# A change to a kernel

A Trainium2 kernel in raw Bass. Each change is traced through the code before it is run; then its result is given, and at the end why.

## The inputs

From the reference program:

~~~python
D_MODEL = 1024
BATCH = 1
SEQ = 256
DEPTH = 1
HEAD_DIM = 64
DIL_GROUPS = ((128, 1), (512, 4), (2048, 16))
N_DIL_GROUPS = 3
DIL_HEADS = 4
MOBA_HEADS = 8
MOBA_BLOCK = 256
MOBA_TOPK = 3
MOBA_Q_CHUNK = 16
N_SELF_HEADS = N_DIL_GROUPS * DIL_HEADS + MOBA_HEADS
REL_BUCKETS = 32
REL_MAX_DIST = 2048
N_MEM = 256
CROSS_HEADS = 4
CROSS_HEAD_DIM = 128
PEER_HEADS = 8
PEER_N_KEYS = 128
PEER_N_EXPERTS = PEER_N_KEYS * PEER_N_KEYS
PEER_KEY_DIM = 256
PEER_TOPK = 16
PEER_TOKEN_CHUNK = 128
RMS_EPS = 1e-6
NEG_INF = -1e30
DIL_WIDTH = N_DIL_GROUPS * 3 * DIL_HEADS * HEAD_DIM
MOBA_WIDTH = 3 * MOBA_HEADS * HEAD_DIM
GATE_WIDTH = 2 * D_MODEL
IN_COLS = DIL_WIDTH + MOBA_WIDTH + GATE_WIDTH
kernel_name = 'hybrid_dilated_moba_peer_layer'
_drawn_inputs = setup_inputs
def setup_inputs(seed: int = 0) -> dict:
    key = jax.random.key(seed)
    ks = jax.random.split(key, 20)
    f32 = jnp.float32
    D = D_MODEL
    def nrm(k, shape, scale):
        return jax.random.normal(k, shape, f32) * scale
    def gain(k, shape):
        return 1.0 + 0.05 * jax.random.normal(k, shape, f32)
    wa = DIL_HEADS * HEAD_DIM
    wb = MOBA_HEADS * HEAD_DIM
    wc = CROSS_HEADS * CROSS_HEAD_DIM
    return {
        'x': nrm(ks[0], (BATCH, SEQ, D), 1.0),
        'mem': nrm(ks[1], (BATCH, N_MEM, D), 1.0),
        'rel_bias': nrm(ks[2], (REL_BUCKETS, N_SELF_HEADS), 0.5),
        'g_mix': gain(ks[3], (DEPTH, D)),
        'w_in': nrm(ks[4], (DEPTH, D, IN_COLS), D ** -0.5),
        'b_gate': nrm(ks[5], (DEPTH, GATE_WIDTH), 0.02),
        'w_branch_a': nrm(ks[6], (DEPTH, wa, D), wa ** -0.5),
        'w_branch_b': nrm(ks[7], (DEPTH, wb, D), wb ** -0.5),
        'w_out': nrm(ks[8], (DEPTH, D, D), D ** -0.5),
        'g_cross': gain(ks[9], (DEPTH, D)),
        'g_mem': gain(ks[10], (DEPTH, D)),
        'w_q_cross': nrm(ks[11], (DEPTH, D, wc), D ** -0.5),
        'w_kv_cross': nrm(ks[12], (DEPTH, D, 2 * wc), D ** -0.5),
        'w_o_cross': nrm(ks[13], (DEPTH, wc, D), wc ** -0.5),
        'g_ffn': gain(ks[14], (DEPTH, D)),
        'w_q_peer': nrm(ks[15], (DEPTH, D, PEER_HEADS * PEER_KEY_DIM), D ** -0.5),
        'peer_sub_keys': nrm(ks[16], (DEPTH, 2, PEER_N_KEYS, PEER_KEY_DIM // 2), (PEER_KEY_DIM // 2) ** -0.5),
        'peer_u': nrm(ks[17], (DEPTH, PEER_N_EXPERTS, D), D ** -0.5),
        'peer_v': nrm(ks[18], (DEPTH, PEER_N_EXPERTS, D), 0.5),
        'g_final': gain(ks[19], (D,)),
    }
def setup_inputs(seed=0):
    import zlib
    import numpy as np
    out = dict(_drawn_inputs(seed))
    spreads = {}
    factors = {'b_gate': 5.849, 'g_cross': 2.932}
    for name, (base, spread) in spreads.items():
        noise = np.random.default_rng([zlib.crc32(name.encode()), seed]).standard_normal(out[name].shape)
        drawn = base * np.exp(spread * noise) if base else spread * noise
        out[name] = jnp.asarray(drawn.astype(out[name].dtype))
    for name, factor in factors.items():
        out[name] = (out[name] * factor).astype(out[name].dtype)
    return out
~~~

## The kernel

This version passes the check below. Parts that the changes do not touch are left out, as marked.

~~~python
from contextlib import ExitStack
import numpy as np
import concourse.bass as bass
from concourse import mybir
ALU = mybir.AluOpType
ACT = mybir.ActivationFunctionType
AX = mybir.AxisListType
F32 = mybir.dt.float32
# ... lines 9 to 14 stand in the diff
TILES = S // P
CHUNKS = D // P
HEAD_DIM = 64
DIL_HEADS, DIL_GROUPS = 4, 3
# ... lines 19 to 21 left out
CROSS_HEADS, CROSS_DIM = 4, 128
PEER_HEADS, PEER_KEYS, TOPK = 8, 128, 16
# ... lines 24 to 43 left out
RAW_RING = 2
SPLIT_RING = 3
RING = 8
GROUP = 2
DIAGS = 4
UNITS = TILES * PEER_HEADS
SLOTS = UNITS * TOPK
GROUPS = SLOTS // GROUP
BUFFERS = 17
SINGLES_FROM = 10
# ... lines 54 to 56 left out
BLOCKS = 20
GATHERED_KEYS = PEER_KEYS - BLOCKS
GATHERED = GATHERED_KEYS * PEER_KEYS
# ... lines 60 to 68 stand in the diff
PICK_STEPS_EARLY, PICK_STEPS_LATE = 4, 3
def over_slots(unit, first, last):
# ... lines 71 to 76 left out
ROUTED_AS = {unit: n for n, unit in enumerate([0] + list(EARLY_ROUTES) + list(LATE_ROUTES))}
# ... lines 78 to 84 left out
for unit, begun in LATE_ROUTES.items():
    for step, at in LATE_STEPS.items():
        ROUTE_AT.setdefault(begun + at, []).append((unit, step))
    RANKS_BEHIND[(begun + 1) // GROUP] = unit
    TOP_BEHIND[(begun + 5) // GROUP] = unit
    ROWS_BEHIND[(begun + 9) // GROUP] = unit
    GATES_AT[begun + 10] = unit
# ... lines 92 to 100 stand in the diff
ONEHOT_AT = {}
GATHER_GATES_BEHIND = {}
# ... lines 103 to 121 stand in the diff
OWN_PLACE = SPLIT_RING
QUERY_UNITS = PEER_HEADS - QUERIES_FIRST
QUERY_SLOTS = QUERY_UNITS * TOPK
BANKS = 4
# ... lines 126 to 129 left out
LOADED_EARLY = {"qkv2": None, "qpeer0": None, "qpeer2": None, "qpeer5": 6, "qpeer6": 7, "qpeer7": 1}
EARLY_BEHIND = {"out1": "qpeer0", "kv0": "qpeer5", "kv1": "qpeer6", "kv2": "qpeer2", "qpeer4": "qpeer7"}
# ... lines 132 to 141 stand in the diff
    for n in range(SLOTS):
        waiting = [b for b in waiting if not GIVEN_FROM.get(b, SLOTS) <= n < BACK.get(b, SLOTS)]
        b = JOINS[n] if n in JOINS else waiting.pop(0)
        waiting.append(b)
# ... lines 146 to 149 left out
BUFFER_OF_SLOT, SLOT_BEFORE = ring_order()
LAST_IN = {b: max(n for n, other in enumerate(BUFFER_OF_SLOT[:BACK.get(b, SLOTS)]) if other == b) for b in GIVEN_FROM}
# ... lines 152 to 163 left out
    before = PANEL_BEFORE.get(name, PANELS[n - SPLIT_RING if n < LAST_SPLIT else n - 1])
# ... lines 165 to 176 left out
def product_order():
    order = []
    def add(name, engine):
        order.append((name, engine))
# ... lines 181 to 225 left out
        for half in range(2):
# ... lines 227 to 250 left out
    for i in range(GROUPS):
        if i - 1 in QUERY_BEHIND:
            add(f"qpeer{QUERY_BEHIND[i - 1]}", "act")
        if i - 3 in QUERY_BEHIND:
            add(f"key_score{QUERY_BEHIND[i - 3]}", "act")
# ... lines 256 to 263 stand in the diff
            add(f"token_gates{GATHER_GATES_BEHIND[i]}", "act")
    return order
PRODUCTS = product_order()
PLACE = {name: n for n, (name, _) in enumerate(PRODUCTS)}
# ... lines 268 to 271 left out
    before = [other for other, _ in PRODUCTS[:PLACE[name]] if BANK_OF[other] == BANK_OF[name]]
# ... lines 273 to 275 left out
def taken_count(name):
    return sum(1 for other, _ in PRODUCTS[:PLACE[name] + 1] if TAKER[other] == TAKER[name])
# ... lines 278 to 283 left out
def build(nc, x_in, mem_in, rel_bias, panels, keys_in, experts, up_in, gain_cols, gain_rows, ident_in,
          onehot_in, mask_in, iota_in, count_in, out):
    with ExitStack() as ctx:
        def sb(name, shape, dt=F32):
            return ctx.enter_context(nc.sbuf_tensor(name, shape, dt))
        def sem(name):
            return ctx.enter_context(nc.semaphore(name))
# ... lines 291 to 298 left out
        late_ring = sb("late_ring", [P, 2 * SPLIT_RING + 2, 2 * D])
        with (nc.sbuf_tensor("h_hi", [P, CHUNKS, S], F32R) as h_hi,
              nc.sbuf_tensor("h_lo", [P, CHUNKS, S], F32R) as h_lo):
# ... lines 302 to 311 stand in the diff
        gains = sb("gains", [P, 48])
        half_b = sb("half_b", [P, 16])
        iota = sb("iota", [P, PAIRS])
# ... lines 315 to 326 stand in the diff
        row_sum = sb("row_sum", [P, SOFTMAXES, TILES])
        row_inv = sb("row_inv", [P, SOFTMAXES, TILES])
# ... lines 329 to 357 left out
        diag = sb("diag", [P, DIAGS, P])
# ... lines 359 to 365 left out
        def part(at, *shape):
# ... lines 367 to 407 left out
        def slot(n):
            return at_buffer(buffer_of(n))
        low_half, high_half = slice(0, P // 2), slice(P // 2, P)
        crossed = raw[:, (RAW_LOADED.index("qpeer4") + 1) % RAW_RING, 0:D]
# ... lines 412 to 427 stand in the diff
        def expert_lists(first, last):
            return by_lists[:, 1, first * TOPK:last * TOPK]
# ... lines 430 to 461 left out
        ps = ctx.enter_context(nc.psum_tensor("ps", [P, BANKS, 512], F32))
# ... lines 463 to 476 left out
        final_row_in = sem("final_row_in")
        product_ready = sem("product_ready")
        taken = {"act": sem("taken_act"), "dve": sem("taken_dve")}
# ... lines 480 to 520 left out
        slot_free = sem("slot_free")
        dots_ready = sem("dots_ready")
        acts_ready = sem("acts_ready")
        diag_ready = sem("diag_ready")
# ... lines 525 to 531 left out
        table_used = sem("table_used")
        count_in_place = sem("count_in_place")
        list_step = sem("list_step")
# ... lines 535 to 537 left out
        blocks_gated = sem("blocks_gated")
        blocks_weighed = sem("blocks_weighed")
        crossed_out = sem("crossed_out")
        crossed_summed = sem("crossed_summed")
# ... lines 542 to 555 left out
        def bank(name):
            return y[:, 0, 0:512] if name in IN_Y else ps[:, BANK_OF[name], :]
        NORM = {"mix": 0, "mem": 1, "cross": 2, "final": 3}
# ... lines 559 to 573 left out
        block = ctx.enter_context(nc.Block())
# ... lines 575 to 640 left out
        def _(pe):
            def begin(name):
                before = product_before(name)
                if before:
                    pe.wait_ge(taken[TAKER[before]], taken_count(before))
                return bank(name)
# ... lines 647 to 719 left out
                def add(weights, moving, k, first=False, last=False):
                    for blk in range(2):
                        at = k * S + blk * P
                        mm = pe.matmul(b[:, blk * S:(blk + 1) * S], weights[:, at:at + P], moving[:, k, :],
                                       start=first and blk == 0, stop=last, skip_group_check=True)
                    return mm
# ... lines 726 to 795 left out
            for branch, first_chunk, chunks in (("A", 0, 2), ("B", 2, 4)):
                for c in range(4):
# ... lines 798 to 800 left out
                    for i in range(2):
                        col = (2 * c + i) * P % width
                        for k in range(chunks):
                            at = k * width + col
# ... lines 805 to 820 left out
            def start_output(t, half):
                cols = slice(half * 512, (half + 1) * 512)
# ... lines 823 to 863 left out
            def cross_output(t):
                for j in range(2):
                    w_high, w_low = panel(f"ocross{j}")
                    dst = y[:, t, j * 512:(j + 1) * 512]
                    for k in range(CROSS_HEADS):
# ... lines 869 to 873 left out
                        cols = slice(k * 512, (k + 1) * 512)
# ... lines 875 to 887 left out
            def first_query_product():
                w_high, w_low = panel("qpeer0")
                b = begin("qpeer0_0")
                def high_part(chunks):
                    for k in chunks:
                        cols = slice(k * S, (k + 1) * S)
# ... lines 894 to 935 left out
            def use_group(t, i):
                pe.wait_ge(diag_ready, i + 1)
                for n in range(i * GROUP, (i + 1) * GROUP):
                    row = slot(n)
                    for half in range(2):
                        at = D + half * 512
                        mm = pe.matmul(y[:, t, half * 512:(half + 1) * 512], diag[:, n % DIAGS, :],
                                       row[:, at:at + 512], start=False, stop=False,
                                       skip_group_check=True)
                    mm.then_inc(slot_free, 1)
# ... lines 946 to 972 left out
            def use_pair(t, i, first):
                pe.wait_ge(diag_ready, i + 1)
                a, b = i * GROUP, i * GROUP + 1
                for half in range(2):
                    cols = slice(half * 512, (half + 1) * 512)
                    down = slice(D + half * 512, D + (half + 1) * 512)
                    for rows in (low_half, high_half):
                        straight = pe.matmul(y[rows, t, cols], diag[rows, a % DIAGS, rows], slot(a)[rows, down],
                                             start=False, stop=False, skip_group_check=True)
                    for rows, to in ((low_half, high_half), (high_half, low_half)):
                        across = pe.matmul(ps[to, half, :], diag[rows, b % DIAGS, rows], slot(b)[rows, down],
# ... lines 984 to 997 stand in the diff
                    b = begin(f"row_turn{t}_{half}")
                    for k in range(4):
                        c = 4 * half + k
                        mm = pe.transpose(b[:, k * P:(k + 1) * P], h_rows[:, t, c * P:(c + 1) * P], ident[:])
                    mm.then_inc(product_ready, 1)
# ... lines 1003 to 1016 stand in the diff
                pe.wait_ge(gate_step, max(gated_count(u) for u in range(*units)))
                pe.transpose(b[:, 0:P], expert_lists(*units), ident[:])
                pe.transpose(b[:, P:2 * P], gate_lists(*units), ident[:]).then_inc(product_ready, 1)
            def token_gates(q):
# ... lines 1021 to 1024 left out
                for j in range(CHUNK):
                    for piece in range(PIECES):
                        mm = pe.matmul(sums[:, :, j], onehots[q % 2][:, :, j],
                                       lists[:, piece, :, q % 2 * CHUNK + j], start=(piece == 0),
                                       stop=(piece == PIECES - 1))
# ... lines 1030 to 1036 stand in the diff
                    mm = pe.matmul(y[:, t, cols], in_block_acts[:, block, t * P:(t + 1) * P], down[:, cols],
                                   start=False, stop=False, skip_group_check=True)
                if t:
                    mm.then_inc(blocks_weighed if block == BLOCKS - 1 else table_used, 1)
            first_of_tile = 0
            last_unit = (UNITS - 1) * TOPK // GROUP
            for i in range(last_unit):
                t = i // (GROUPS // TILES)
                if i == 0:
                    query_product(2, 0)
                    for name in LAST_IN_CROSSED:
                        pe.wait_ge(taken[TAKER[name]], taken_count(name))
                if i == 4:
# ... lines 1050 to 1056 stand in the diff
                if i in (0, 5):
                    query_turn(2, i // 5)
# ... lines 1059 to 1063 left out
                    half_query(QUERY_BEHIND[i - 1], 1)
                if i - 3 in QUERY_BEHIND:
# ... lines 1066 to 1073 stand in the diff
                    token_gates(GATHER_GATES_BEHIND[i])
# ... lines 1075 to 1089 stand in the diff
                                   row[:, at:at + 512], start=False, stop=False, skip_group_check=True)
                    if s == TOPK - 1 and half == 0:
                        mm.then_inc(first_half_summed, 1)
                mm.then_inc(slot_free, 1)
        @block.scalar
        def _(act):
# ... lines 1096 to 1103 left out
            def split_panel(n):
# ... lines 1105 to 1109 left out
                if n >= SPLIT_RING:
                    act.wait_ge(product_ready, PLACE[place_free_behind(n)] + 1)
                nc.scalar.copy(split_parts(n)[0], raw_panel(n)).then_inc(w_hi_ready, 1)
# ... lines 1113 to 1118 left out
            def take(name):
                act.wait_ge(product_ready, PLACE[name] + 1)
                return bank(name)
            def took(instruction):
                instruction.then_inc(taken["act"], 1)
# ... lines 1124 to 1138 left out
            def turned(stage, dst, gain, first=0):
                for c in range(first, 4):
                    b = take(f"turn_{stage}{c}")
                    for k in range(2):
                        i = nc.scalar.activation(dst[:, 2 * c + k, :], b[:, k * S:(k + 1) * S], ACT.Copy,
                                                 scale=gains[:, gain + 2 * c + k:gain + 2 * c + k + 1])
# ... lines 1145 to 1165 left out
            def take_gate(j):
                pace(f"gate{j}")
                b = take(f"gate{j}")
                for k in range(2):
                    at = 2 * j + k
# ... lines 1171 to 1220 left out
            def take_queries(j):
                b = take(f"qcross{j}")
                took(nc.scalar.activation(qcT[:, 2 * j:2 * j + 2, :].rearrange("p a b -> p (a b)"), b, ACT.Copy,
                                          scale=-(CROSS_DIM ** -0.5)))
# ... lines 1225 to 1256 left out
            def rows_square(t, half):
                cols = slice(half * 512, (half + 1) * 512)
# ... lines 1259 to 1286 left out
            def weigh(u, g):
                act.wait_ge(dots_ready, u * (TOPK // GROUP) + (g + 1))
# ... lines 1289 to 1292 left out
                act.wait_ge(acts_ready, u * (TOPK // GROUP) + (g + 1))
                for s in range(g * GROUP, (g + 1) * GROUP):
                    i = nc.scalar.activation(acts[:, s:s + 1], acts[:, s:s + 1], ACT.Copy,
                                             scale=gathered_gates(u)[:, s:s + 1])
                i.then_inc(weights_ready, 1)
                act.wait_ge(weights_ready, u * (TOPK // GROUP) + (g + 1))
                if u or g * GROUP >= DIAGS - GROUP:
                    act.wait_ge(slot_free, u * TOPK + (GROUP * (g + 1) - DIAGS))
                for s in range(g * GROUP, (g + 1) * GROUP):
                    i = nc.scalar.activation(diag[:, s % DIAGS, :], ident[:], ACT.Copy, scale=acts[:, s:s + 1])
                i.then_inc(diag_ready, 1)
# ... lines 1304 to 1336 left out
            rows_root(1)
            expert_softmax(0)
# ... lines 1339 to 1349 stand in the diff
                    took(nc.scalar.copy(rowsT[:, 4 * half:4 * half + 4, t * P:(t + 1) * P],
# ... lines 1351 to 1360 stand in the diff
                nc.scalar.copy(ranked[:, 1, 1, :], ranked_i[:, 1, :]).then_inc(ranks_cast, 1)
            def cast_top(u):
                act.wait_ge(top_ready, ROUTED_AS[u] + 1)
                nc.scalar.copy(top_places[:], top_at[:]).then_inc(top_cast, 1)
                nc.scalar.activation(neg_top[:], top[:, 0:1], ACT.Copy, scale=-1.0).then_inc(top_negated, 1)
                act.wait_ge(top_negated, late_place(u))
            def cast_rows(u):
                act.wait_ge(pick_step, picked_count(u))
                nc.scalar.copy(expert_rows(u), expert_lists(u, u + 1)).then_inc(experts_ready, 1)
            def take_up(j):
                b = take(f"up{j}")
                if j % 4 == 0:
                    act.wait_ge(slot_free, LAST_IN[(14, 10, 12)[j // 4]] + 1)
                took(nc.scalar.activation(in_block_acts[:, 2 * j:2 * j + 2, :].rearrange("p a b -> p (a b)"), b,
                                          ACT.Gelu))
# ... lines 1376 to 1381 stand in the diff
            for i in range((UNITS - 1) * TOPK // GROUP):
                weigh(i // (TOPK // GROUP), i % (TOPK // GROUP))
# ... lines 1384 to 1410 left out
                if i in TAKE_UP_BEHIND:
                    take_up(TAKE_UP_BEHIND[i])
# ... lines 1413 to 1426 stand in the diff
            act.wait_ge(first_half_summed, 1)
            nc.scalar.activation(last_squares[:, 0:512], y[:, 1, 0:512], ACT.Square, scale=D ** -0.5,
                                 accum_out=half_sq[:, 0:1]).then_inc(half_sq_ready, 1)
            act.wait_ge(slot_free, UNITS * TOPK)
# ... lines 1431 to 1443 left out
        def _(dve):
            def take(name):
                dve.wait_ge(product_ready, PLACE[name] + 1)
                return bank(name)
            def took(instruction):
                instruction.then_inc(taken["dve"], 1)
            split = [0]
            def split_panel(n):
                dve.wait_ge(w_hi_ready, n + 1)
                high, low = split_parts(n)
                nc.vector.tensor_tensor(low, raw_panel(n), high.bitcast(F32), ALU.subtract).then_inc(w_lo_ready, 1)
# ... lines 1455 to 1487 left out
            nc.vector.tensor_scalar(half_b[:], gains[:, 32:48], 0.5, None, ALU.mult).then_inc(half_b_ready, 1)
# ... lines 1489 to 1647 left out
            def route_step_of(u, k):
# ... lines 1649 to 1676 left out
                elif k == 6:
# ... lines 1678 to 1681 left out
                    at = 0
# ... lines 1683 to 1775 left out
            def route_others():
# ... lines 1777 to 1796 left out
                nc.vector.tensor_scalar(neg_top[:], top[:, 0:1], -1.0, None, ALU.mult).then_inc(rest_step, 1)
# ... lines 1798 to 1809 left out
            def gate_weights(u):
                if u == 1:
                    nc.vector.tensor_copy(expert_lists(0, 1), expert_f[:])
                done = 3 * ROUTED_AS[u]
                dve.wait_ge(top_exp_ready, ROUTED_AS[u] + 1)
                nc.vector.reciprocal(top_inv[:], top_sum[:]).then_inc(gate_step, 1)
                dve.wait_ge(gate_step, done + 1)
                nc.vector.tensor_scalar(gate_lists(u, u + 1), top_exp[:], top_inv[:, 0:1], None, ALU.mult
                                        ).then_inc(gate_step, 1)
                dve.wait_ge(gate_step, done + 2)
# ... lines 1820 to 1824 left out
            def dot(n):
# ... lines 1826 to 1828 left out
                if n >= len(FIRST_BUFFERS) + 2 and not stepped and not single_before:
                    if s % GROUP:
                        dve.wait_ge(dots_ready, n // GROUP)
                    else:
                        dve.wait_ge(first_dots, n // GROUP)
                dve.wait_ge(slot_in[buffer_of(n)], landed_count(n))
                row = slot(n)[:, 0:D]
# ... lines 1836 to 1848 left out
            def lay_block_rows():
                nc.vector.tensor_scalar(block_rows,
                                        count_row[:, 0:BLOCKS].unsqueeze(2).to_broadcast([P, BLOCKS, LISTED]),
                                        float(GATHERED_KEYS), None, ALU.add).then_inc(count_step, 1)
                dve.wait_ge(count_step, 2)
            def take_lists(t):
# ... lines 1855 to 1880 stand in the diff
                elif q == 0:
                    dve.wait_ge(slot_free, LAST_IN[11] + 1)
                tokens = slice(q * CHUNK, (q + 1) * CHUNK)
                nc.vector.tensor_tensor(onehots[q % 2], counts[:],
                                        column_of[:, tokens].unsqueeze(1).to_broadcast([P, PEER_KEYS, CHUNK]),
                                        ALU.is_equal).then_inc(onehot_ready, 1)
            def listed_gates(q):
# ... lines 1888 to 1892 left out
                if k >= 2:
                    dve.wait_ge(product_ready, PLACE[f"token_gates{2 * k - 3}"] + 1)
                tokens = slice(k * LISTED, (k + 1) * LISTED)
                shape = [P, BLOCKS, LISTED]
                nc.vector.tensor_tensor(in_block, block_rows,
                                        row_of[:, tokens].unsqueeze(1).to_broadcast(shape), ALU.is_equal
                                        ).then_inc(onehot_step, 1)
                dve.wait_ge(onehot_step, k + 1)
# ... lines 1901 to 1910 stand in the diff
                dve.wait_ge(slot_free, (UNITS - 1) * TOPK + s - DIAGS + 1)
                nc.vector.tensor_scalar(diag[:, s % DIAGS, :], ident[:], acts[:, s:s + 1],
                                        gathered_gates(UNITS - 1)[:, s:s + 1], ALU.mult, ALU.mult
                                        ).then_inc(last_diag, 1)
# ... lines 1915 to 1922 left out
            def list_last_rows():
                choice_step(UNITS - 1, 0)
                for half in range(2):
                    nc.vector.tensor_scalar(last_rows_f[:, half, :], expert_lists(UNITS - 1, UNITS)[:, TOPK - HALVED:], 2.0,
                                            float(half), ALU.mult, ALU.add).then_inc(last_rows_step, 1)
# ... lines 1928 to 1938 stand in the diff
                for half in range(2):
                    cols = slice(half * 512, (half + 1) * 512)
                    nc.vector.scalar_tensor_tensor(x[:, t, cols], y[:, t, cols], rstd[:, n, t:t + 1],
                                                   g_final_row[:, cols], ALU.mult, ALU.mult
                                                   ).then_inc(final_ready, 1)
            for n in range((UNITS - 1) * TOPK):
# ... lines 1945 to 1955 left out
                if n in WEIGHTS_AT:
                    weigh_acts(WEIGHTS_AT[n])
                if n in ONEHOT_AT:
                    listed_gates(ONEHOT_AT[n])
# ... lines 1960 to 1972 stand in the diff
                                    ).then_inc(first_sq_ready, 1)
            nc.vector.tensor_tensor(gained, y[:, 1, 0:512], g_final_row[:, 0:512], ALU.mult
# ... lines 1975 to 1978 left out
            nc.vector.scalar_tensor_tensor(x[:, 1, 512:D], y[:, 1, 512:D], rstd[:, n, 1:2], g_final_row[:, 512:D],
                                           ALU.mult, ALU.mult).then_inc(final_ready, 1)
        @block.gpsimd
        def _(pool):
# ... lines 1983 to 1995 left out
            for j in range(8):
                pool.wait_ge(taken["act"], taken_count(f"gate{j}"))
                g = gate_pair(j)
                nc.gpsimd.tensor_scalar(g, g, 0.5, 0.5, ALU.mult, ALU.add).then_inc(gates_ready, 1)
            for c in range(4):
                pool.wait_ge(taken["dve"], taken_count(f"branchB{c}"))
# ... lines 2002 to 2009 left out
            for i in range(2):
                pool.wait_ge(taken["act"], taken_count(f"cross_o{i}_1"))
# ... lines 2012 to 2022 left out
            for n in range(SLOTS - HALVED):
# ... lines 2024 to 2029 left out
                if n == OWN_PLACE_OVER:
                    pool.wait_ge(product_ready, PLACE["ocross1_1"] + 1)
                if n == FIRST_BUFFERS.index(10):
                    pool.wait_ge(product_ready, PLACE["qpeer0_1"] + 1)
# ... lines 2034 to 2043 stand in the diff
                if SLOT_BEFORE[n] is not None:
                    wait_apart(pool, slot_free, SLOT_BEFORE[n] + 1)
# ... lines 2046 to 2054 left out
            for i in range(HALVED):
                n = SLOTS - HALVED + i
                wait_apart(pool, slot_free, SLOT_BEFORE[n] + 1)
# ... lines 2058 to 2086 left out
def shape_constants():
# ... lines 2088 to 2090 left out
    for at in range(LINE):
# ... lines 2092 to 2095 left out
        for head in range(SELF_HEADS):
            group = head // DIL_HEADS
# ... lines 2098 to 2101 left out
    return np.eye(P, dtype=np.float32), onehot, mask, iota, np.arange(PEER_KEYS, dtype=np.float32)[None]
# ... lines 2103 to 2105 left out
def kernel(**inputs):
# ... lines 2107 to 2119 left out
    up = a["peer_u"][0][GATHERED:].reshape(BLOCKS, P, CHUNKS, P).transpose(0, 3, 2, 1).reshape(BLOCKS, P, D)
# ... lines 2121 to 2136 left out
~~~

## The check

Each version is built for the chip and then run in the instruction-level simulator with its race detector on. The run must end, and the outputs must be finite and agree with the reference within bounds. A version can fail by a data race, a semaphore race, a deadlock, NaN or inf, wrong values, a read of memory that it has not written, or a refusal by the build. The simulator fills memory that was never written with NaN and refuses most reads of bytes that still belong to an earlier tile.

## Change 1, to the kernel above

~~~diff
--- before.py
+++ after.py
@@ -9,6 +9,7 @@
 F32R = mybir.dt.float32r
 U32 = mybir.dt.uint32
 BF16 = mybir.dt.bfloat16
+F16 = mybir.dt.float16
 P = 128
 D = 1024
 S = 256
@@ -60,9 +61,10 @@
 CHUNK = 16
 LISTED = 2 * CHUNK
 TOKEN_CHUNKS = S // CHUNK
-PIECES = 3
+PIECES = 2
 SUMS = 3
 TO_WHOLE = 1.5 * 2 ** 23
+GATE_SCALE = 2.0 ** 14
 ROUTE_STEPS = 15
 WAITING_STEPS = (2, 3, 4, 7, 8, 9, 10, 13, 14)
 RANK_STEPS_EARLY, RANK_STEPS_LATE = 9, 8
@@ -92,9 +94,14 @@
 LAST_ROWS_AT = LATE_ROUTES[UNITS - 1] + 12
 TURN_BEHIND = {7: 0, 9: 1}
 TAKE_TURN_BEHIND = {8: 0, 10: 1}
-UP_FROM = 36
-UP_BEHIND = {UP_FROM + b: b for b in range(BLOCKS)}
-TAKE_UP_BEHIND = {UP_FROM + 2 * j + 2: j for j in range(BLOCKS // 2)}
+UP_FROM, UP_TO = 36, 60
+UP_PARTS = 2
+UP_BEHIND, TAKE_UP_BEHIND = {}, {}
+for n in range(UP_PARTS * BLOCKS):
+    group = UP_FROM + n * (UP_TO - UP_FROM) // (UP_PARTS * BLOCKS)
+    UP_BEHIND.setdefault(group, []).append((n // UP_PARTS, n % UP_PARTS))
+    if n % (2 * UP_PARTS) == 2 * UP_PARTS - 1:
+        TAKE_UP_BEHIND[group + 1] = n // (2 * UP_PARTS)
 LISTS_BEHIND = {46: 0, 61: 1}
 LISTS_AT = {97: 0, 127: 1}
 COUNT_AT = 90
@@ -103,19 +110,19 @@
 TAKE_GATES_BEHIND = {}
 WEIGHTS_AT = {}
 for q in range(TOKEN_CHUNKS):
-    begun = 112 + 4 * q
+    begun = 118 + 4 * q
     ONEHOT_AT[begun] = q
     GATHER_GATES_BEHIND[(begun + 2) // GROUP] = q
     TAKE_GATES_BEHIND[(begun + 2) // GROUP + 1] = q
-    if q % 2:
-        WEIGHTS_AT[begun + 8] = q // 2
-DOWN_FROM, DOWN_TO = 92, 115
+    WEIGHTS_AT[begun + 7] = q
+DOWN_FROM, DOWN_TO = 94, 117
 DOWN_BEHIND = {}
 for b in range(BLOCKS):
     for t in range(TILES):
         group = DOWN_FROM + (TILES * b + t) * (DOWN_TO - DOWN_FROM) // (TILES * BLOCKS)
         DOWN_BEHIND.setdefault(group, []).append((b, t))
-FINISHED_BEHIND, FINISHED_AT = 117, 238
+SQUARED_BEHIND = 118
+PLAIN_LAST = 2
 PLAIN_GROUPS = (PEER_HEADS * TOPK // GROUP,)
 QUERY_BEHIND = {10: 3, 15: 4, 20: 5, 25: 6, 32: 7}
 LAST_SPLIT = PANELS.index("qpeer2")
@@ -132,10 +139,10 @@
 RAW_LOADED = [name for name in PANELS if name not in LOADED_EARLY]
 FIRST_BUFFERS = [0, 5, 8, 2, 3, 4, 9, 10, 11, 12]
 PRODUCT_BUFFER = 13
-JOINS = {22: 14, 24: 15, 58: 6, 67: 7, 79: 1, 190: 11, 196: 16}
-JOINED_BEHIND = {190: "token_gates15"}
-GIVEN_FROM = {15: 67, 14: 70, 10: 85, 11: 97, 12: 100}
-BACK = {JOINS[n]: n for n in (190, 196)}
+JOINS = {22: 14, 24: 15, 58: 6, 67: 7, 79: 1, 134: 16, 194: 11}
+JOINED_BEHIND = {134: f"up{BLOCKS // 2 - 1}", 194: f"token_gates{TOKEN_CHUNKS - 1}"}
+GIVEN_FROM = {15: 67, 14: 70, 10: 86, 11: 102, 12: 104}
+BACK = {JOINS[n]: n for n in JOINED_BEHIND}
 def ring_order():
     waiting, user = list(FIRST_BUFFERS), {}
     buffers, before = [], []
@@ -256,8 +263,9 @@
         if i in TURN_BEHIND:
             for half in range(2):
                 add(f"row_turn{TURN_BEHIND[i]}_{half}", "act")
-        if i in UP_BEHIND and UP_BEHIND[i] % 2:
-            add(f"up{UP_BEHIND[i] // 2}", "act")
+        for b, part in UP_BEHIND.get(i, ()):
+            if b % 2 and part == UP_PARTS - 1:
+                add(f"up{b // 2}", "act")
         if i in LISTS_BEHIND:
             add(f"lists{LISTS_BEHIND[i]}", "dve")
         if i in GATHER_GATES_BEHIND:
@@ -302,10 +310,9 @@
             pass
         with nc.sbuf_tensor("rowsT", [P, CHUNKS, S], F32) as rowsT:
             pass
-        gate_sums = sb("gate_sums", [P, SUMS, BLOCKS, LISTED])
-        sb("behind_sums", [P, CHUNKS * S - SUMS * LISTED * BLOCKS])
-        counts = sb("counts", [P, PEER_KEYS, CHUNK], BF16)
-        gates_even = sb("gates_even", [P, PIECES, BLOCKS, LISTED], BF16)
+        sb("in_rowsT", [P, CHUNKS * S])
+        counts = sb("counts", [P, PEER_KEYS, CHUNK], F16)
+        gates_even = sb("gates_even", [P, PIECES, BLOCKS, LISTED], F16)
         used = PEER_KEYS * CHUNK // 2 + PIECES * BLOCKS * LISTED // 2
         sb("behind_counts", [P, CHUNKS * S - used])
         ident = sb("ident", [P, P])
@@ -315,12 +322,12 @@
         keysT = sb("keysT", [P, 2, PEER_KEYS])
         with nc.sbuf_tensor("qpT", [P, 2, 2, S], F32) as qpT:
             pass
-        row_of = sb("row_of", [P, S], BF16)
-        column_of = sb("column_of", [P, S], BF16)
-        gate_piece = sb("gate_piece", [P, PIECES, S], BF16)
+        row_of = sb("row_of", [P, S], F16)
+        column_of = sb("column_of", [P, S], F16)
+        gate_piece = sb("gate_piece", [P, PIECES, S], F16)
         gate_rest = sb("gate_rest", [P, P])
         count_row = sb("count_row", [P, PEER_KEYS])
-        sb("behind_queries", [P, P])
+        sb("behind_queries", [P, 2 * P])
         work = sb("work", [P, TOPK * PAIRS])
         neg_max = sb("neg_max", [P, SOFTMAXES, TILES])
         row_max = sb("row_max", [P, SOFTMAXES, TILES])
@@ -412,16 +419,17 @@
         behind_gain = raw[:, RAW_LOADED.index("qpeer4") % RAW_RING, D:2 * D]
         behind_crossed = raw[:, (RAW_LOADED.index("qpeer4") + 1) % RAW_RING, D:2 * D]
         part_of_list = BLOCKS * LISTED // 2
-        gates_odd = behind_gain[:, 0:PIECES * part_of_list].bitcast(BF16).rearrange(
+        gates_odd = behind_gain[:, 0:PIECES * part_of_list].bitcast(F16).rearrange(
             "p (a b t) -> p a b t", a=PIECES, b=BLOCKS)
-        in_block, block_rows = (behind_crossed[:, at:at + part_of_list].bitcast(BF16).rearrange(
+        in_block, block_rows = (behind_crossed[:, at:at + part_of_list].bitcast(F16).rearrange(
             "p (b t) -> p b t", b=BLOCKS) for at in (0, part_of_list))
         given = late_ring[:, 0:2 * SPLIT_RING, :].rearrange("p a b -> p (a b)")
         products_at = LATE[PRODUCT_BUFFER - RING] * PANEL
         products = [given[:, products_at + i * D:products_at + (i + 1) * D] for i in range(2)]
         in_block_acts = given[:, 0:BLOCKS * S].rearrange("p (b t) -> p b t", b=BLOCKS)
-        onehots = [given[:, at:at + PEER_KEYS * CHUNK // 2].bitcast(BF16).rearrange("p (e t) -> p e t", e=PEER_KEYS)
+        onehots = [given[:, at:at + PEER_KEYS * CHUNK // 2].bitcast(F16).rearrange("p (e t) -> p e t", e=PEER_KEYS)
                    for at in (8 * D, 9 * D)]
+        gate_sums = given[:, 5 * D:5 * D + SUMS * CHUNK * BLOCKS].rearrange("p (s b t) -> p s b t", s=SUMS, b=BLOCKS)
         tables = [x[:, 0, :], x[:, 1, :]] + [given[:, at:at + D] for at in (6 * D, 7 * D)]
         last_squares, gained = given[:, 5 * D:6 * D], given[:, 6 * D:6 * D + 512]
         by_lists = scores.rearrange("p (u c) -> p u c", u=UNITS)
@@ -984,14 +992,22 @@
                                            start=first, stop=False, skip_group_check=True)
                 straight.then_inc(slot_free, 1)
                 across.then_inc(slot_free, 1)
-            def sum_crossed(t):
-                pe.wait_ge(crossed_out, t + 1)
-                for half in range(2):
+            def sum_crossed(t, halves):
+                for half in halves:
+                    pe.wait_ge(crossed_out, 2 * t + half + 1)
                     cols = slice(half * 512, (half + 1) * 512)
                     for rows, to in ((low_half, high_half), (high_half, low_half)):
                         mm = pe.matmul(y[to, t, cols], ident[rows, rows], crossed[rows, cols],
                                        start=False, stop=False, skip_group_check=True)
                 mm.then_inc(crossed_summed, 1)
+            def use_alone(t, n, at):
+                row = slot(n)
+                for rows, to in ((low_half, high_half), (high_half, low_half)):
+                    straight = pe.matmul(y[rows, t, 0:512], at[rows, rows], row[rows, D:D + 512],
+                                         start=False, stop=False, skip_group_check=True)
+                    across = pe.matmul(ps[to, 1, :], at[rows, rows], row[rows, D + 512:2 * D],
+                                       start=False, stop=False, skip_group_check=True)
+                return straight, across
             def row_turn(t):
                 pe.wait_ge(h_rows_ready, t + 1)
                 for half in range(2):
@@ -1003,14 +1019,16 @@
             def table(j):
                 pe.wait_ge(table_in[j % len(tables)], 16 * (j // len(tables) + 1))
                 return tables[j % len(tables)]
-            def up_product(block):
+            def up_product(block, part_of_it):
                 name = f"up{block // 2}"
-                b = bank(name) if block % 2 else begin(name)
+                b = bank(name) if block % 2 or part_of_it else begin(name)
                 up = table(block)
-                for k in range(CHUNKS):
+                chunks = CHUNKS // UP_PARTS
+                for k in range(part_of_it * chunks, (part_of_it + 1) * chunks):
                     mm = pe.matmul(b[:, block % 2 * S:(block % 2 + 1) * S], up[:, k * P:(k + 1) * P], rowsT[:, k, :],
                                    start=(k == 0), stop=(k == CHUNKS - 1))
-                mm.then_inc(product_ready if block % 2 else table_used, 1)
+                if part_of_it == UP_PARTS - 1:
+                    mm.then_inc(product_ready if block % 2 else table_used, 1)
             def turn_lists(t):
                 b = begin(f"lists{t}")
                 units = (t * PEER_HEADS, (t + 1) * PEER_HEADS)
@@ -1030,7 +1048,7 @@
                 mm.then_inc(product_ready, 1)
             def weigh_block(block, t):
                 if block == 0:
-                    pe.wait_ge(blocks_gated, TOKEN_CHUNKS // 2)
+                    pe.wait_ge(blocks_gated, TOKEN_CHUNKS)
                 down = table(BLOCKS + block)
                 for half in range(2):
                     cols = slice(half * 512, (half + 1) * 512)
@@ -1050,7 +1068,7 @@
                     query_product(2, 1)
                 if i in PLAIN_GROUPS:
                     use_group(t, i)
-                    pe.wait_ge(crossed_out, 1)
+                    pe.wait_ge(crossed_out, 2)
                     first_of_tile = i + 1
                 else:
                     use_pair(t, i, i == first_of_tile)
@@ -1066,8 +1084,8 @@
                     key_score(QUERY_BEHIND[i - 3])
                 if i in TURN_BEHIND:
                     row_turn(TURN_BEHIND[i])
-                if i in UP_BEHIND:
-                    up_product(UP_BEHIND[i])
+                for block, part_of_it in UP_BEHIND.get(i, ()):
+                    up_product(block, part_of_it)
                 if i in LISTS_BEHIND:
                     turn_lists(LISTS_BEHIND[i])
                 if i in GATHER_GATES_BEHIND:
@@ -1075,15 +1093,25 @@
                 for block, tile in DOWN_BEHIND.get(i, ()):
                     weigh_block(block, tile)
                 if i == first_of_tile + 1 and t:
-                    sum_crossed(0)
+                    sum_crossed(0, range(2))
             for g in range(SINGLES_FROM // GROUP):
-                use_pair(1, last_unit + g, False)
-            sum_crossed(1)
+                pe.wait_ge(diag_ready, last_unit + g + 1)
+                for n in range((last_unit + g) * GROUP, (last_unit + g + 1) * GROUP):
+                    straight, across = use_alone(1, n, diag[:, n % DIAGS, :])
+                    across.then_inc(slot_free, 1)
+                if g == 2:
+                    sum_crossed(1, [0])
             for s in range(SINGLES_FROM, TOPK):
                 pe.wait_ge(last_diag, s - SINGLES_FROM + 1)
                 if s >= TOPK - HALVED:
                     pe.wait_ge(last_down_in[s - (TOPK - HALVED)], 16)
                 row = slot((UNITS - 1) * TOPK + s)
+                if s < TOPK - PLAIN_LAST:
+                    straight, across = use_alone(1, (UNITS - 1) * TOPK + s, diag[:, s % DIAGS, :])
+                    across.then_inc(slot_free, 1)
+                    continue
+                if s == TOPK - 1:
+                    sum_crossed(1, [1])
                 for half in range(2):
                     at = D + half * 512
                     mm = pe.matmul(y[:, 1, half * 512:(half + 1) * 512], diag[:, s % DIAGS, :],
@@ -1339,11 +1367,11 @@
             for take_step in (take_query_tile, take_turned_query, take_scores_tile):
                 for h in range(2):
                     take_step(h, 1)
-            def take_crossed(t):
-                act.wait_ge(slot_free, (UNITS - 1) * TOPK + SINGLES_FROM if t else PEER_HEADS * TOPK)
+            def take_crossed(t, half, used):
+                act.wait_ge(slot_free, used)
                 if t:
                     act.wait_ge(crossed_summed, t)
-                nc.scalar.copy(crossed, ps[:, 0:2, :].rearrange("p a b -> p (a b)")).then_inc(crossed_out, 1)
+                nc.scalar.copy(crossed[:, half * 512:(half + 1) * 512], ps[:, half, :]).then_inc(crossed_out, 1)
             def take_row_turn(t):
                 for half in range(2):
                     b = take(f"row_turn{t}_{half}")
@@ -1351,10 +1379,12 @@
                                         b.rearrange("p (k c) -> p k c", k=4)))
             def take_gates(q):
                 b = take(f"token_gates{q}")
-                if q >= 2 * SUMS:
-                    act.wait_ge(blocks_gated, q // 2 - SUMS + 1)
-                took(nc.scalar.copy(gate_sums[:, q // 2 % SUMS, :, q % 2 * CHUNK:(q % 2 + 1) * CHUNK],
-                                    b[:, 0:CHUNK * BLOCKS].rearrange("p (b t) -> p b t", b=BLOCKS)))
+                if q == 0:
+                    act.wait_ge(slot_free, LAST_IN[12] + 1)
+                if q >= SUMS:
+                    act.wait_ge(blocks_gated, q - SUMS + 1)
+                took(nc.scalar.activation(gate_sums[:, q % SUMS], b[:, 0:CHUNK * BLOCKS].rearrange(
+                    "p (b t) -> p b t", b=BLOCKS), ACT.Copy, scale=1.0 / GATE_SCALE))
             def cast_ranks(u):
                 act.wait_ge(route_step, ranked_count(u))
                 nc.scalar.activation(ranked[:, 1, 0, :], ranked_i[:, 0, :], ACT.Copy, scale=float(PEER_KEYS))
@@ -1376,6 +1406,7 @@
             def final_squares(t):
                 nc.scalar.activation(x[:, t, :], y[:, t, :], ACT.Square,
                                      accum_out=sumsq[:, NORM["final"], t:t + 1]).then_inc(sumsq_ready, 1)
+            def final_root(t):
                 act.wait_ge(meansq_ready, NORM["final"] + t + 1)
                 nc.scalar.activation(root[:, NORM["final"], t:t + 1], meansq[:, NORM["final"], t:t + 1],
                                      ACT.Sqrt).then_inc(root_ready, 1)
@@ -1413,14 +1444,20 @@
                 if i in TAKE_GATES_BEHIND:
                     take_gates(TAKE_GATES_BEHIND[i])
                 if i == PEER_HEADS * TOPK // GROUP:
-                    take_crossed(0)
-                if i == FINISHED_BEHIND:
+                    for half in range(2):
+                        take_crossed(0, half, PEER_HEADS * TOPK)
+                if i == SQUARED_BEHIND:
                     act.wait_ge(blocks_weighed, 1)
                     final_squares(0)
             for g in range(SINGLES_FROM // GROUP):
                 weigh(UNITS - 1, g)
-            take_crossed(1)
+                if g == 0:
+                    final_root(0)
+                if g == 2:
+                    take_crossed(1, 0, (UNITS - 1) * TOPK)
             for s in range(SINGLES_FROM, TOPK):
+                if s == TOPK - 1:
+                    take_crossed(1, 1, UNITS * TOPK - PLAIN_LAST)
                 act.wait_ge(last_dot, s - SINGLES_FROM + 1)
                 nc.scalar.activation(acts[:, s:s + 1], dots[:, s:s + 1], ACT.Gelu).then_inc(last_act, 1)
             load_sqrt_table()
@@ -1855,26 +1892,19 @@
                 b = take(f"lists{t}")
                 picked, weight = b[:, 0:P], b[:, P:2 * P]
                 cols = slice(t * P, (t + 1) * P)
-                done = 6 * t
+                done = 3 * t
                 nc.vector.tensor_scalar(gate_rest[:], picked, 1.0 / PEER_KEYS, 0.5 / PEER_KEYS - 0.5, ALU.mult, ALU.add
                                         ).then_inc(list_step, 1)
-                nc.vector.tensor_copy(gate_piece[:, 0, cols], weight)
+                nc.vector.tensor_scalar(gate_piece[:, 0, cols], weight, GATE_SCALE, None, ALU.mult)
                 dve.wait_ge(list_step, done + 1)
                 nc.vector.tensor_scalar(row_of[:, cols], gate_rest[:], TO_WHOLE, TO_WHOLE, ALU.add, ALU.subtract
                                         ).then_inc(list_step, 1)
                 dve.wait_ge(list_step, done + 2)
-                nc.vector.tensor_tensor(gate_rest[:], weight, gate_piece[:, 0, cols], ALU.subtract
-                                        ).then_inc(list_step, 1)
+                nc.vector.scalar_tensor_tensor(gate_piece[:, 1, cols], weight, GATE_SCALE, gate_piece[:, 0, cols],
+                                               ALU.mult, ALU.subtract).then_inc(list_step, 1)
                 took(nc.vector.scalar_tensor_tensor(column_of[:, cols], row_of[:, cols], -float(PEER_KEYS), picked,
                                                     ALU.mult, ALU.add))
                 dve.wait_ge(list_step, done + 3)
-                nc.vector.tensor_copy(gate_piece[:, 1, cols], gate_rest[:]).then_inc(list_step, 1)
-                dve.wait_ge(list_step, done + 4)
-                nc.vector.tensor_tensor(gate_rest[:], gate_rest[:], gate_piece[:, 1, cols], ALU.subtract
-                                        ).then_inc(list_step, 1)
-                dve.wait_ge(list_step, done + 5)
-                nc.vector.tensor_copy(gate_piece[:, 2, cols], gate_rest[:]).then_inc(list_step, 1)
-                dve.wait_ge(list_step, done + 6)
             def onehot(q):
                 if q >= 2:
                     dve.wait_ge(product_ready, PLACE[f"token_gates{q - 2}"] + 1)
@@ -1901,10 +1931,10 @@
                 shape = [P, PIECES, BLOCKS, LISTED]
                 nc.vector.tensor_tensor((gates_even, gates_odd)[k % 2][:], in_block.unsqueeze(1).to_broadcast(shape),
                                         gate_piece[:, :, tokens].unsqueeze(2).to_broadcast(shape), ALU.mult)
-            def weigh_acts(k):
-                dve.wait_ge(taken["act"], taken_count(f"token_gates{2 * k + 1}"))
-                part_of_acts = in_block_acts[:, :, k * LISTED:(k + 1) * LISTED]
-                nc.vector.tensor_tensor(part_of_acts, part_of_acts, gate_sums[:, k % SUMS], ALU.mult
+            def weigh_acts(q):
+                dve.wait_ge(taken["act"], taken_count(f"token_gates{q}"))
+                part_of_acts = in_block_acts[:, :, q * CHUNK:(q + 1) * CHUNK]
+                nc.vector.tensor_tensor(part_of_acts, part_of_acts, gate_sums[:, q % SUMS], ALU.mult
                                         ).then_inc(blocks_gated, 1)
             def last_weight_diag(s):
                 dve.wait_ge(last_act, s - SINGLES_FROM + 1)
@@ -1928,11 +1958,13 @@
                 dve.wait_ge(last_rows_step, 2)
                 nc.vector.tensor_copy(last_rows[:].rearrange("p a b -> p (a b)"),
                                       last_rows_f[:].rearrange("p a b -> p (a b)")).then_inc(last_rows_ready, 1)
-            def finish(t):
+            def final_mean(t):
                 n = NORM["final"]
                 dve.wait_ge(sumsq_ready, TILES * n + t + 1)
                 nc.vector.tensor_scalar(meansq[:, n, t:t + 1], sumsq[:, n, t:t + 1], 1.0 / D, EPS, ALU.mult, ALU.add
                                         ).then_inc(meansq_ready, 1)
+            def finish(t):
+                n = NORM["final"]
                 dve.wait_ge(root_ready, n + t + 1)
                 nc.vector.reciprocal(rstd[:, n, t:t + 1], root[:, n, t:t + 1]).then_inc(rstd_ready, 1)
                 dve.wait_ge(rstd_ready, n + t + 1)
@@ -1960,13 +1992,16 @@
                     onehot(ONEHOT_AT[n])
                 if n == LAST_ROWS_AT:
                     list_last_rows()
-                if n == FINISHED_AT:
-                    dve.wait_ge(final_row_in, 16)
-                    finish(0)
+            dve.wait_ge(final_row_in, 16)
             for s in range(TOPK):
                 dot((UNITS - 1) * TOPK + s)
-                if s >= SINGLES_FROM:
-                    last_weight_diag(s)
+                if s == 0:
+                    final_mean(0)
+                if s == 4:
+                    finish(0)
+                if s > SINGLES_FROM:
+                    last_weight_diag(s - 1)
+            last_weight_diag(TOPK - 1)
             n = NORM["final"]
             dve.wait_ge(half_sq_ready, 1)
             nc.vector.tensor_scalar(half_sq[:, 2:3], half_sq[:, 0:1], EPS, None, ALU.add
@@ -2034,10 +2069,7 @@
                 if n == FIRST_BUFFERS.index(12):
                     pool.wait_ge(product_ready, PLACE["qpeer1_1"] + 1)
                 if n in BACK.values():
-                    if n in JOINED_BEHIND:
-                        pool.wait_ge(product_ready, PLACE[JOINED_BEHIND[n]] + 1)
-                    else:
-                        pool.wait_ge(blocks_gated, TOKEN_CHUNKS // 2)
+                    pool.wait_ge(product_ready, PLACE[JOINED_BEHIND[n]] + 1)
                 elif n in JOINS:
                     over = [name for name in LOADED_EARLY if LOADED_EARLY[name] == JOINS[n]]
                     pool.wait_ge(product_ready, PLACE[over[0] if over else "qpeer2_1"] + 1)
~~~

### Trace

1. Hunks in order.
 - Constants: F16, `PIECES` 3→2, `GATE_SCALE`.
 - Up products cut into two parts over groups 36–59.
 - Gate chunks begin at 118+4q and weighing is per chunk; `DOWN_FROM` becomes 94; `SQUARED_BEHIND`, `PLAIN_LAST`.
 - `JOINS`/`GIVEN_FROM`/`BACK`: buffer 16 joins at 134, buffer 11 returns at 194.
 - `product_order` for up. `gate_sums` moves to `given[5D:]`, buffers become F16, padding changes.
 - PE: `sum_crossed` by halves, `use_alone`, `up_product` parts, `weigh_block` wait 16, tail loops.
 - ACT: `take_crossed` by half, `take_gates` scale and waits, `final_root` split off.
 - DVE: `take_lists` with two pieces, `weigh_acts(q)`, `final_mean`, the tail shifted by one slot.
 - Pool: every `BACK` slot waits on a product.

2. Space. The `qpT` region holds 2·2·256 = 1024 floats. Now 128 (`row_of`) + 128 (`column_of`) + 256 (`gate_piece`) + 128 + 128 + 256 (`behind_queries`) = 1024. `in_rowsT` is 2048 floats, the size of `rowsT`. `gates_odd` is 2·320 = 640, inside D. All close.

3. Does `gate_sums` at 5D overlap anything live? It spans 5120 to 5120+3·16·20 = 6080. `in_block_acts` ends at 20·256 = 5120 and tables start at 6D. `take_up` guards the 4D–5D part (j=8,9) with `LAST_IN[12]`, so the 4D–6D place is buffer 12. `take_gates(0)` waits `slot_free, LAST_IN[12] + 1`. `last_squares` reuses 5D–6D only at the end, after PE passed `blocks_gated` 16. Closed.

4. Number ranges. Softmax gates are at most 1, times 16384, below the F16 maximum. The two pieces carry about 22 bits, and the factor 1/`GATE_SCALE` undoes the scale. Rows and columns up to 127 are exact. `onehots`, `counts`, `in_block`, `block_rows`, `gates_even`, `gates_odd` and the pieces all became F16, so the matmul operands agree.

5. `take_lists`: steps per tile are `gate_rest`, `row_of`, `gate_piece[1]`, so `done = 3 * t` is right. `gate_piece[0]` precedes the `row_of` instruction, and the wait on done+2 covers it, since the Vector queue is strict FIFO. `weight` is the only PSUM tensor in the new `scalar_tensor_tensor`. Is `column_of`, now last and unwaited by `list_step`, read too early? Lists are taken at n=97 and 127, and the readers of those columns are chunks 0 (n=118) and 8 (n=150), with many waited dots between. Closed.

6. Up parts: group = 36 + floor(0.6n). n=0→36, n=3→37 (taken at 38); n=16→45, n=19→47 (taken at 48); n=39→59 (taken at 60). Even block part 0 begins the bank; block 1 continues it. `start=(k == 0)` of the odd block clears bits only after the even block has finished. `lists0` at 46 falls inside up4 (45–47). Before the change up5 began at 46 ahead of `lists0` and ended at 47, the same interleaving; now up4's bank predecessor must differ from `lists0`. `BANK_OF` is left out, but up5 then also stood just behind `lists0` in the order, as up4 does now. No printed line puts them in one bank. PE at 45 waiting for up3 is met by ACT at i=46, whose `weigh(46)` needs `slot_free` 90, group 44. No cycle.

7. Gate chunks. q=0: onehot at n=118, PE group 60, ACT 61, `weigh_acts` at 125. q=7: 146, 74, 75, 153. q=15: 178, 90, 91, 185. ACT at 61+2q needs dots to 123+4q, before DVE's 125+4q. `take_gates(q)` waits `blocks_gated` q−2, given by `weigh_acts(q-3)` at n=113+4q, already behind. The ring of three is safe. `weigh_block` waits 16 at group 94, and n=185 is reachable then. Down ends at 94+floor(39·23/40) = 116, before the squares at 118.

8. Ring. Slot 134 in buffer 16 waits on up9 (group 59, slots to 119), the last reader of `rowsT`; the address of buffer 16 is in left-out lines. Slot 194 waits on `token_gates15`, the last reader of the onehots. `BACK` = {16: 134, 11: 194}. No load waits for a later slot.

9. Crossed halves, tile 0: ACT at 64 posts `crossed_out` 1 and 2 after `slot_free` 128. The plain group waits 2 before pair 65 restarts the banks, and `sum_crossed(0)` posts 1. Tile 1 half 0: `slot_free` 240 means pair 119 is done, and bank 0 gets no later write, since `use_alone` writes only `ps[to, 1, :]`. ACT posts 3 after `weigh` g=2; PE needs 3 after g=2. Half 1: 240+10+4 = 254 precedes the plain s=14. ACT posts 4 before act 15, and PE waits 4 at s=15 after issuing s=14. Overwriting `crossed` waits `crossed_summed` 1, after both halves were read.

10. Deadlock in the tail? `last_weight_diag(13)` needs `last_act` 4 and `slot_free` 250, both earlier. It follows dot(14), and ACT's stop at 254 precedes only act 15. Diag 14 needs `last_act` 5, already given. Diag 15 needs `last_act` 6, after `take_crossed`. It closes.

11. `use_alone` values: `y` columns 0:512 go straight and columns 512: go to the opposite half in bank 1, which `sum_crossed(1,[1])` turns back before the last matmul. Half 0's sums finish before `first_half_summed`. `slot_free` is on the last matmul of each slot, and MATMULs complete in order. Correct.

12. Row tiles: `sum_crossed(1,[0])` sends low rows to `y[high]` shortly after a straight from high rows into `y[high]`. Formerly `take_crossed` waited 250 first; now only 240. The Trainium skill's PSUM page says different row tiles in one bank × quadrant can collide if simultaneous, while also stating MATMULs start and complete in program order. Whether the check treats two accesses on one queue as unordered is not shown. This stays a risk on the chip.

13. Final norm of tile 0: the mean after dot(240), `final_root` after `weigh` g=0 (needs dot 241, which DVE issues next), `finish(0)` at s=4. Counts `sumsq_ready`, `meansq_ready` and `root_ready` are unchanged in number. No cycle.

14. Weighing: values, counts and buffer ownership close. The riskiest new access is ACT's read of `ps` bank 0 while the tail still accumulates; it is closed by `slot_free` 240 and `use_alone` touching only bank 1. The residue is the row-tile adjacency in step 12 and the left-out bank rule. A pass is forecast.

Verdict before the run: it passes the check (chance of passing: 76 in 100).

### Result

The version failed with a data race.

~~~text
PsumBankConflict: PSUM bank conflict (core 0): PE WRITE(y) and the earlier PE WRITE(y) both use PSUM bank 6, partitions 64-95, and nothing orders them: the earlier instruction is PE instruction #4058 and engine PE is only synchronized with PE instructions through #4043. PSUM collision: two Tensor Engine matmuls from different row tiles (stationary operands at SBUF partitions 64 and 0, tiling mode 64x64) write the same PSUM bank quadrant (partitions 64-127 and 64-127) without ordering. The PE array runs different row tiles of one tiling mode concurrently; on trn2 this is NRT error 1004 (PSUM_COLLISION) at 4 or more fp32 columns per matmul and silently wrong sums at 1-2 columns.
Prior Instruction I-4952 :  PE Matmult out=[dt.float32@y_set+132096:[[2048, 64], [1, 512]]] in=[dt.float32@arena_set+1448960:[[22528, 64], [1, 512]], dt.float32@diag_set+32960:[[512, 64], [1, 64]]] start_tensor_calc=False stop_tensor_calc=False tile_size=(64, 64) tile_position=(64, 64) 
Current Instruction I-4955 :  PE Matmult wait:S[crossed_out]>=3 out=[dt.float32@y_set+132096:[[2048, 64], [1, 512]]] in=[dt.float32@raw_set:[[4096, 64], [1, 512]], dt.float32@ident_set:[[128, 64], [1, 64]]] start_tensor_calc=False stop_tensor_calc=False tile_size=(64, 64) tile_position=(0, 64) 
~~~

## Trying a fix

Step 12 found it: #4058 is slot 245's high straight, I-4955 the low-to-high sum; order reaches #4043, slot 241's end. Slot 246's straights would collide next. A repair needs order on both sides: behind `crossed_out` 4 (`slot_free` 254), before plain slot 15, without extra waits.

~~~diff
--- before.py
+++ after.py
@@ -1100,6 +1100,4 @@
                     straight, across = use_alone(1, n, diag[:, n % DIAGS, :])
                     across.then_inc(slot_free, 1)
-                if g == 2:
-                    sum_crossed(1, [0])
             for s in range(SINGLES_FROM, TOPK):
                 pe.wait_ge(last_diag, s - SINGLES_FROM + 1)
@@ -1112,5 +1110,5 @@
                     continue
                 if s == TOPK - 1:
-                    sum_crossed(1, [1])
+                    sum_crossed(1, (1, 0))
                 for half in range(2):
                     at = D + half * 512
~~~

Half 1 goes first, so its wait for 4 puts every `use_alone` write through slot 253 behind both sums; only full-array matmuls surround them, as plain group 64 already stands before pair 65. Half 0 is still copied early. `crossed_summed` ends at 2, as before the change. The lower wait for 3 repeats tile 0's pattern. A fault later in the tail could still show. Chance of passing: 85 in 100.

The patched version passed the check.

The run confirms the cure: the reported pair is gone and no later fault showed; the patched version was not run on a chip. It gives up half 0's early sum between slots 245 and 246, though its early copy stays. The forecast's "behind both sums" reverses the order: `use_alone` writes through slot 253 complete before both sums. The collision with slot 246 was read from the code, not run.

## Why change 1 failed

The deciding rule stands in the message and on the Trainium skill's PSUM page, which measured error 1004 for different row tiles at four or more columns. Before the change, `take_crossed(1)` waited `slot_free` for `(UNITS - 1) * TOPK + SINGLES_FROM` = 250, behind every pair, and only full-array matmuls followed the sum. A chip is exposed whenever the two writes overlap; that overlap was not run.

The trace in hindsight. Step 12 had the pair in hand. It set the collision rule against "MATMULs start and complete in program order" and left the matter as a risk on the chip.

Program order of starts and ends does not stop overlap. The Trainium skill's tensor-engine page has row tiles running concurrently, about 4 ns apart, and its PSUM page leaves synchronisation between them to software. The lost 250 wait, which step 12 quoted, was that synchronisation.

Step 12 also missed the reverse pair, the sum's writes of `y[low]` and `y[high]` before slot 246's straights. `diag_ready` for g=3 rests on `slot_free` 244, so it does not order that pair. The patched version has neither neighbour: its sums stand between plain slots 254 and 255.

ACT's `weigh` g=2, which runs ahead of the copy of half 0, already waits for `slot_free` 242; that is the order through #4043, still short of the 246 that slot 245 needs. For ACT's read of `ps` bank 0, the 240 of steps 9 and 14 is enough. Step 14 names that read as the riskiest access; it is closed, and the PE pair was the open one.

To carry over. When a change moves matmuls so that different row tiles of one tiling mode write one PSUM bank and quadrant, check each such pair, before and after the moved code, for a wait or an explicit drain that puts the later write behind the earlier one's completion, directly or through other engines. PE queue order does not supply it.
